# A change to a kernel

A Trainium2 kernel in raw Bass. Each change is traced through the code before it is run; then its result is given, and at the end why.

## The inputs

From the reference program:

~~~python
D_MODEL = 1024
BATCH = 1
SEQ = 256
DEPTH = 2
GRID_W = 64
Q_BLOCK = 128
ROPE_THETA = 10000.0
EPS = 1e-6
MLA_HEADS = 6
MLA_NOPE = 64
MLA_ROPE = 32
MLA_V = 64
MLA_Q_RANK = 256
MLA_KV_RANK = 128
GQA_HEADS = 6
GQA_KV_HEADS = 2
GQA_DIM = 64
GMLP_GROUPS = 4
GMLP_DIM = 64
GMLP_CHUNK = 128
W_A = MLA_HEADS * MLA_V
W_B = GQA_HEADS * GQA_DIM
W_C = GMLP_GROUPS * GMLP_DIM
D_MIX = W_A + W_B + W_C
IN_SPLITS = (MLA_Q_RANK, MLA_KV_RANK, MLA_ROPE, W_B, GQA_KV_HEADS * GQA_DIM, GQA_KV_HEADS * GQA_DIM, 2 * W_C)
D_IN = 1568
MEM_TOKENS = 256
MEM_HEADS = 4
MEM_DIM = 128
D_FF = 2816
CONV_W = 3
CTX_LEN = 256
N_MOD = 9
NA_HEADS = 8
NA_HEAD_DIM = 64
NA_WIDTH = NA_HEADS * NA_HEAD_DIM
NA_KH = 8
NA_KW = 16
POOL_WINDOWS = (2, 4, 8, 16)
POOL_GROUPS = len(POOL_WINDOWS)
POOL_WIDTH = D_MODEL - NA_WIDTH
POOL_GROUP_DIM = POOL_WIDTH // POOL_GROUPS
EVEN_IN_WIDTH = 3 * NA_WIDTH + POOL_WIDTH
EVEN_MIX_WIDTH = NA_WIDTH + POOL_WIDTH
CONV_WIDTH = D_MODEL
CONV_K = 3
def setup_inputs(seed=0):
    out = dict(first_inputs(seed))
    for name, value in second_inputs(seed + 1).items():
        if name != "x":
            out[name + "_2"] = value
    return out
def setup_inputs(seed=0):
    import zlib
    import numpy as np
    out = dict(_drawn_inputs(seed))
    spreads = {}
    factors = {'gmlp_v_norm': 2.925,
     'gmlp_b_s': 3.085,
     'mem_x_norm': 8.0,
     'mem_kv_norm': 6.295,
     'ffn_conv_b': 6.422,
     'mod_b_2': 3.265,
     'norm_g_2': 4.061,
     'na_rpb_2': 8.0,
     'pool_scale_2': 3.022,
     'final_g_2': 2.83}
    for name, (base, spread) in spreads.items():
        noise = np.random.default_rng([zlib.crc32(name.encode()), seed]).standard_normal(out[name].shape)
        drawn = base * np.exp(spread * noise) if base else spread * noise
        out[name] = jnp.asarray(drawn.astype(out[name].dtype))
    for name, factor in factors.items():
        out[name] = (out[name] * factor).astype(out[name].dtype)
    return out
~~~

## The kernel

This version passes the check below. Parts that the changes do not touch are left out, as marked.

~~~python
from contextlib import ExitStack
import numpy as np
import concourse.bass as bass
from concourse import mybir
F32 = mybir.dt.float32
F32R = mybir.dt.float32r
BF16 = mybir.dt.bfloat16
ALU = mybir.AluOpType
ACT = mybir.ActivationFunctionType
AXX = mybir.AxisListType.X
P, T, D, DEPTH = 128, 256, 1024, 2
KT = D // P
DFF = 2816
NF = DFF // P
NG = NF // 2
TPB = 16
RAW, RING, MODRING = 3, 3, 2
LOOPS = (NG - 1) // 2
# ... lines 19 to 28 stand in the diff
        out += [(f"in{l}", 88), (f"vv{l}", 16), (f"uq{l}", 12), (f"nope{l}", 3), (f"va{l}", 3), (f"pad{l}", 6),
                (f"out{l}", 64), (f"mk{l}", 32), (f"mv{l}", 32), (f"mq{l}", 32), (f"mo{l}", 32), (f"f{l}", 33 * TPB)]
    out += [("ctx", 33 * TPB), ("x0a", 33 * TPB), ("ck", 32), ("cv", 64 - 32), ("eq", 32), ("ek", 32), ("ev", 32), ("eu", 32),
            ("pool", 4), ("padp", 12), ("eo", 64), ("x0b", 33 * TPB), ("x1a", 33 * TPB),
            ("cin", 192), ("co", 64), ("x1b", 33 * TPB)]
    return out
P0, _p = {}, 0
for _name, _n in stage_sizes():
    P0[_name] = _p
    _p += _n
assert _p % TPB == 0
NBLK = _p // TPB
def output_counts():
    out = []
    for l in range(DEPTH):
# ... lines 44 to 46 left out
    out += [("ck", 4), ("cv", 4), ("eq", 4), ("ek", 4), ("ev", 4), ("eu", 4), ("pooled", 4), ("pool", 4), ("natt", 8),
            ("eo", 8), ("cin", 24), ("co", 8)]
    return out
O0, _o = {}, 0
for _name, _n in output_counts():
    O0[_name] = _o
    _o += _n
BLOCK_END, FULL_COUNT = {}, {}
_full = [0] * 4
for _name, _n in output_counts():
    _stage = _name.rstrip("01") if _name[-1] in "01" else _name
    for _j in range(_n):
        _end = None
        if _stage in ("mv", "cv", "ev", "eu"):
            _end = P0[_name] + 16 * (_j // 2 + 1) if _j % 2 else None
        elif _stage in ("in", "out", "mk", "mq", "ck", "eq", "ek", "eo", "cin", "co"):
            _end = P0[_name] + KT * (_j + 1)
        elif _stage == "uq":
            _end = P0[_name] + 2 * (_j + 1)
        elif _stage == "mo":
            _end = P0[_name] + 4 * (_j + 1)
        if _end is not None and _end % TPB == 0:
            BLOCK_END[O0[_name] + _j] = _end // TPB
        else:
            _full[(O0[_name] + _j) % 4] += 1
            FULL_COUNT[O0[_name] + _j] = _full[(O0[_name] + _j) % 4]
NORMS = []
for _l in range(DEPTH):
    NORMS += [(f"mix{_l}", 8, ((0, 8, D),)), (f"c{_l}", 3, ((0, 1, 128), (1, 3, 256))),
              (f"y{_l}", 8, ((0, 3, 384), (3, 6, 384), (6, 8, 256))),
              (f"mem{_l}", 8, ((0, 8, D),)), (f"memx{_l}", 8, ((0, 8, D),)), (f"my{_l}", 4, None), (f"f{_l}", 8, ((0, 8, D),))]
# ... lines 78 to 88 stand in the diff
        + [(f"ng{i}{j}", 8) for i in range(DEPTH) for j in range(3)]
        + [("ps", 4), ("cw", 24), ("mid", 8), ("final", 8), ("mb0", NMOD), ("mb1", NMOD)]):
    PCOL[_name] = _c
    _c += _n
NPAR = _c
CCOL, _c = {}, 0
for _name, _n in (("ident", 128), ("ones", 128), ("bd", 128), ("rot", 128), ("ck", 256), ("sk", 256), ("cg", 256),
                  ("sg", 256), ("eps", 1), ("mask", 64)):
    CCOL[_name] = _c
    _c += _n
NCON = _c
A_QM, A_KM, A_VM, A_QB, A_VB, A_C, A_KP, A_GV, A_U, A_VV, A_RT = 0, 1536, 3072, 3840, 4864, 5120, 5888, 6144, 6400, 6912, 7424
A_MK, A_MV, A_MQ = 0, 1024, 2048
A_Q, A_KL, A_KC, A_VL, A_VC, A_UT, A_BP = 0, 1024, 2048, 3072, 4096, 5120, 6144
# ... lines 103 to 113 stand in the diff
    def __init__(self, eng, sem):
        self.eng, self.sem, self.n, self.i, self.per = eng, sem, 0, None, 0
    def value(self):
        return self.n if self.i is None else self.n + self.i * self.per
    def link(self, ins):
        self.n += 1
        ins.then_inc(self.sem, 1)
        self.eng.wait_ge(self.sem, self.value())
    def enter(self, i, per):
        self.i, self.per, self.start = i, per, self.n
    def leave(self, trips):
        assert self.n - self.start == self.per, (self.n - self.start, self.per)
        self.n = self.start + self.per * trips
        self.i = None
def two_blocks(nc, stream, modstream, x, mem, ctxin, crow, ccrow, params, consts, smallw, smallb, smallg, bpool, rpb, out):
    es = ExitStack()
    with es:
        def sb(name, shape, dt=F32):
            return es.enter_context(nc.sbuf_tensor(name, shape, dt))
        def sem(name):
            return es.enter_context(nc.semaphore(name))
# ... lines 135 to 139 left out
        X = sb("X", [P, KT, T])
# ... lines 141 to 143 left out
        NS = sb("NS", [P, 2, KT, T])
        SQ, TN = NS[:, 0], NS[:, 1]
        Gh = sb("Gh", [P, 4, T], F32R)
        Gl = sb("Gl", [P, 4, T], F32R)
        Y = sb("Y", [P, KT, T])
        PR = sb("PR", [P, 2, 512])
        PT = sb("PT", [P, 4, T])
        STD = PT
        AR = sb("AR", [P, NAR])
# ... lines 153 to 157 left out
        HG = sb("HG", [P, 8])
        MODL = sb("MODL", [P, DEPTH * NMOD])
        MODC = sb("MODC", [P, NMODC])
        MSC = sb("MSC", [P, 2, 8])
# ... lines 162 to 165 left out
        bank = [es.enter_context(nc.psum_tensor(f"bank{b}", [P, 512], F32)) for b in range(8)]
        raw_loaded = [sem(f"raw_loaded{s}") for s in range(RAW)]
        mod_loaded = [sem(f"mod_loaded{s}") for s in range(MODRING)]
        hi_ready, lo_ready, w_used, mod_used = sem("hi_ready"), sem("lo_ready"), sem("w_used"), sem("mod_used")
        full = [sem(f"psum_full{b}") for b in range(4)]
        free = [sem(f"psum_free{b}") for b in range(4)]
        act_step, dve_step = sem("act_step"), sem("dve_step")
        n_sq, n_sum, n_std, n_app, n_hi, n_lo = (sem(s) for s in (
            "norm_squared", "norm_summed", "norm_deviation", "norm_applied", "norm_hi", "norm_lo"))
# ... lines 175 to 181 stand in the diff
            "const_in", "par_in", "x_in", "mem_in", "ctx_in", "c_in", "sw_in", "bp_in", "bias_in", "out_done"))
        c_silu, zeros_ready = sem("c_silu"), sem("zeros_ready")
        evac, qk_std, vv_std, vv_ready, kp_raw, y_half, qk_norm, rope_in = (sem(s) for s in (
            "act_evacuated", "qk_deviation", "vv_deviation", "vv_normed", "kp_raw", "dve_evacuated", "qk_normed", "roped"))
        qk_sq, qk_sum, cx_free, mixed_done, ubuf, out_ready, z_copy, mask_done = (sem(s) for s in (
# ... lines 187 to 190 left out
        def par(name, j=0, n=1):
            return PAR[:, PCOL[name] + j:PCOL[name] + j + n]
# ... lines 193 to 196 left out
        def obank(o):
            return bank[4 + o % 4]
# ... lines 199 to 203 left out
        ident, ones, bdiag, rot = con("ident"), con("ones"), con("bd"), con("rot")
        eps = con("eps", 1)
        KBUF = {"h": (Hh, Hl), "g": (Gh, Gl)}
        def gain(name, t):
            if name in MODULATED:
                return GS[:, t:t + 1]
            return par(name, t)
        MODULATED = {"ctx": (MODC, 0, 0, "ng00"), "x0a": (MODL, 0, 0, "ng00"), "cn": (MODC, 0, 3, "ng01"),
                     "xn": (MODL, 0, 3, "ng01"), "x0b": (MODL, 0, 6, "ng02"), "x1a": (MODL, NMOD, 0, "ng10"),
                     "x1n": (MODL, NMOD, 3, "ng11"), "x1b": (MODL, NMOD, 6, "ng12")}
        MODORD = {n: i for i, n in enumerate(["ctx", "x0a", "cn", "xn", "x0b", "x1a", "x1n", "x1b"])}
        def shift(name, t):
            m, base, j, _ = MODULATED[name]
            return m[:, base + j * 8 + t:base + j * 8 + t + 1]
        def source(name):
            if name.startswith("c") and name[1:].isdigit():
                return ar(A_C, 3)
            if name.startswith("y") or name.startswith("my") or name in ("ey", "oy"):
                return Y[:, :, :]
            if (name.startswith("mem") and not name.startswith("memx")) or name in ("ctx", "cn"):
                return CX[:, :, :]
            return X[:, :, :]
# ... lines 226 to 231 stand in the diff
        def _(sp):
            sp.dma_start(X[:, :, :], x).then_inc(x_in, 16)
            sp.dma_start(CON[:, :], consts).then_inc(const_in, 16)
            sp.dma_start(PAR[:, :], params).then_inc(par_in, 16)
            loaded = 0
            def load(n, i=None, step=0):
                if n >= RAW or i is not None:
                    sp.wait_ge(lo_ready, n - RAW + 1 if i is None else i * PERIT + (n - RAW + 1))
                src = stream[n] if i is None else stream[bass.ds(i * PERIT + n, 1)].rearrange("o p f -> (o p) f")
                sp.dma_start(wraw[:, n % RAW, :], src).then_inc(raw_loaded[n % RAW], 16)
            def load_mod(u, i=None, per=0):
                sp.wait_ge(mod_used, u + 1 if i is None else i * per + (u + 1))
                src = modstream[u] if i is None else modstream[bass.ds(i * per + u, 1)].rearrange("o p f -> (o p) f")
                sp.dma_start(modw[:, u % MODRING, :], src).then_inc(mod_loaded[u % MODRING], 16)
            for f in FFNS:
# ... lines 247 to 249 left out
                per = MODS_PER_IT.get(f, 0)
                with sp.Fori(0, LOOPS) as i:
                    for c in range(2):
                        for k in range(3):
                            load(b0 + 4 + 3 * c + k, i)
                        for k in range(per // 2):
                            load_mod(MOD_START[f] + per // 2 * c + k, i, per)
# ... lines 257 to 263 stand in the diff
        def _(pool):
            pool.dma_start(CX[:, :, :], mem).then_inc(mem_in, 16)
            pool.dma_start(cb[:, 0, :], crow.partition_broadcast(P)).then_inc(c_in, 16)
            pool.dma_start(cb[:, 1, :], ccrow.partition_broadcast(P)).then_inc(c_in, 16)
            for l in range(DEPTH):
                if l:
                    pool.wait_ge(mixed_done, l)
                pool.dma_start(SW[:, 0:512], smallw[l]).then_inc(sw_in, 16)
                pool.dma_start(SW[:, 512:768], smallg[l].partition_broadcast(P)).then_inc(sw_in, 16)
                for g in range(4):
                    r = 64 * (g % 2)
# ... lines 275 to 281 stand in the diff
            pool.wait_ge(n_lo, NTILES["xn"] + 8)
            pool.wait_ge(n_hi, NTILES["xn"] + 8)
            for t in range(2):
                for r in range(2):
                    for h in range(8):
                        src = bass.AP(tensor=rpb.tensor, offset=h * 15 * 128 + (7 - (2 * t + r)) * 128,
                                      ap=[[1, 64], [128, 4], [1, 64]])
                        dst = NS[64 * r:64 * r + 64].rearrange("p a k t -> p (a k) t")[:, 2 * h + t, :] \
                            .rearrange("p (a b) -> p a b", a=4)
                        pool.dma_start(dst, src).then_inc(bias_in, 16)
        @block.tensor
        def _(pe):
            state = {"block": -1}
            def open_block(n, i=None):
                pe.wait_ge(lo_ready, n + 1 if i is None else i * PERIT + (n + 1))
# ... lines 297 to 304 left out
            def three(outp, whl, ahl, start, stop, flip=False, skip=False):
                last = None
                for j, (a, b) in enumerate(((0, 0), (0, 1), (1, 0))):
# ... lines 308 to 311 left out
            def claim(o):
                if o // 4 > 0:
                    pe.wait_ge(free[o % 4], o // 4)
            def wait_h(name, k):
                pe.wait_ge(n_lo, NTILES[name] + k + 1)
            def feature(stage, name, outs, kt, src="h", k0=0, first=0, p=None, o=None):
                hh, hl = KBUF[src]
                p = P0[stage] if p is None else p
                o = O0[stage] if o is None else o
                for m in range(outs):
                    claim(o)
                    for k in range(kt):
# ... lines 324 to 326 left out
                        last = three(obank(o)[:, 0:T], tile_at(p), (hh[:, k0 + k, :], hl[:, k0 + k, :]), k == 0, k == kt - 1)
# ... lines 328 to 332 left out
            def tokens(stage, name, kt, w, src="h", k0=0, p=None, o=None):
                hh, hl = KBUF[src]
                p = P0[stage] if p is None else p
                o = O0[stage] if o is None else o
                for tt in range(2):
                    claim(o + tt)
                for k in range(kt):
# ... lines 340 to 342 left out
                    for tt in range(2):
                        s = slice(tt * P, tt * P + P)
                        last = three(obank(o + tt)[:, 0:w * P], tile_at(p, w),
                                     (hh[:, k0 + k, s], hl[:, k0 + k, s]), k == 0, k == kt - 1, flip=True)
                        if k == kt - 1 and tt == 0:
                            last.then_inc(full[(o + tt) % 4], 1)
                    p += w
                    if p % TPB == 0 and k < kt - 1:
                        last.then_inc(w_used, 1)
# ... lines 352 to 361 stand in the diff
                last = pe.matmul(bank[0][:, 0:P], ZB[:, 0:P], ZB[:, 0:P], start=True, stop=True)
                last.then_inc(w_used, 1)
            def attention(h0, n, o0, keys, single, q_of, k_of, v_of, place):
                nk = keys // P
                def scores(a):
# ... lines 367 to 370 left out
                    for qt in range(2):
                        for kk in range(keys // T):
                            b = bank[qt][:, kk * T:kk * T + T] if single else bank[h % 2][:, qt * T:qt * T + T]
                            last = pe.matmul(b, q_of(a)[:, qt * P:qt * P + P], k_of(a, kk), start=True, stop=True)
                    last.then_inc(s_full, 1)
                def transposes(a):
# ... lines 377 to 381 left out
                    for qt in range(2):
                        for k in range(nk):
                            b = bank[2 + k // 2][:, (k % 2) * T + qt * P:(k % 2) * T + qt * P + P] if single else \
                                bank[2 + h % 2][:, k * T + qt * P:k * T + qt * P + P]
                            src = PR[:, qt, k * P:k * P + P] if single else PR[:, h % 2, qt * T + k * P:qt * T + k * P + P]
                            last = pe.transpose(b, src, ident)
# ... lines 388 to 401 left out
                        transposes(a - 1)
                    if a >= 2:
                        values(a - 2)
            def ffn(name):
                f, b0 = FI[name], P0[name] // TPB
                pe.wait_ge(n_std, NSUMS[name] + 1)
                for b in range(4):
                    pe.matmul(bank[b][:, :], ZB[:, 0:P], ZB[:, :], start=True, stop=False, skip_group_check=True)
                def up(g2, n, i, gval):
                    pe.wait_ge(up_free, gval)
                    for half in range(2):
                        open_block(n + half, i)
                        for ft in range(2):
                            for k in range(KT):
                                if i is None and half == 0 and ft == 0:
                                    wait_h(name, k)
                                last = three(bank[4 + 2 * g2 + half][:, ft * T:ft * T + T],
# ... lines 419 to 421 left out
                def down(g2, n, i, gval, final=False):
                    open_block(n, i)
                    pe.wait_ge(g_lo, gval)
                    for ft in range(2):
                        for m in range(KT):
                            last = three(bank[m // 2][:, T * (m % 2):T * (m % 2) + T], tile_at(n * TPB + ft * KT + m),
                                         (Gh[:, 2 * g2 + ft, :], Gl[:, 2 * g2 + ft, :]), False, final and ft == 1, skip=True)
                    last.then_inc(w_used, 1)
                up(0, b0, None, NG * f + 1)
                with pe.Fori(0, LOOPS) as i:
# ... lines 432 to 435 left out
                down(0, b0 + 32, None, NG * f + NG, final=True)
# ... lines 437 to 546 left out
            for g in range(4):
# ... lines 548 to 550 left out
                pe.wait_ge(y_half, YV("pool_lo", g))
# ... lines 552 to 562 left out
            feature("eo", "ey", 8, KT)
            norm_sum("x0b")
            ffn("x0b")
            norm_sum("x1a")
            ffn("x1a")
            norm_sum("x1n")
            feature("cin", "x1n", 24, KT)
            feature("co", "oy", 8, KT)
            norm_sum("x1b")
            ffn("x1b")
            norm_sum("final")
        @block.scalar
        def _(act):
            chain = Chain(act, act_step)
            st = {"hi": 0, "ev": 0}
            def split_hi(n, i=None):
                slot = n % RAW
                loads = 16 * (n // RAW + 1)
                act.wait_ge(raw_loaded[slot], loads if i is None else i * (16 * PERIT // RAW) + loads)
                if n >= RING:
                    act.wait_ge(w_used, n - RING + 1 if i is None else i * PERIT + (n - RING + 1))
                act.activation(whi[:, n % RING, :], wraw[:, slot, :], ACT.Copy).then_inc(hi_ready, 1)
            def hi_upto(n):
                while st["hi"] <= min(n, NBLK):
# ... lines 587 to 595 stand in the diff
                n, groups = NINFO[name]
                if groups:
                    norm_square(name)
                    norm_rest(name)
                else:
                    plain_hi(name)
            def norm_square(name):
# ... lines 603 to 631 stand in the diff
                source_ready(name)
                for t in range(n):
                    act.activation(hh[:, t, :], Y[:, t, :], ACT.Copy).then_inc(n_hi, 1)
            def evacuate(dst, src, o, block_, func=ACT.Copy, scale=1.0, **kw):
                if block_ is not None:
                    hi_upto(block_ + 2)
                wait_full(act, o)
                act.activation(dst, src, func, scale=scale, **kw).then_inc(free[o % 4], 1)
# ... lines 640 to 643 left out
            def blk(stage, tiles):
                return (P0[stage] + tiles - 1) // TPB
            def attend(h0, n, o0, keys, single):
                nk = keys // P
                for a in range(n + 1):
                    if a < n:
# ... lines 650 to 654 left out
                        for qt in range(2):
                            src = bank[qt][:, :] if single else bank[h % 2][:, qt * T:qt * T + T]
                            dst = PR[:, qt, :] if single else PR[:, h % 2, qt * T:qt * T + T]
# ... lines 658 to 675 left out
            def ffn(name):
# ... lines 677 to 679 left out
                def group(g2, cnt, i, gs, n):
                    def at(m):
                        return cnt + m if i is None else i * 2 + (cnt + m)
                    act.wait_ge(w_used, n + 2 if i is None else i * PERIT + (n + 2))
                    gb, vb = bank[4 + 2 * g2], bank[5 + 2 * g2]
                    if conv:
                        if f or gs:
                            act.wait_ge(g_lo, at(0))
                        for part, (b, buf) in enumerate(((gb, A_CG), (vb, A_CV))):
                            for ft in range(2):
# ... lines 690 to 694 left out
                                last = act.activation(AR[:, buf + ft * T:buf + ft * T + T], b[:, ft * T:ft * T + T],
                                                      ACT.Identity, bias=bb, scale=w)
# ... lines 697 to 700 left out
                def group_end(g2, cnt, i):
                    def at(m):
                        return cnt + m if i is None else i * 2 + (cnt + m)
# ... lines 704 to 709 left out
                    act.activation(Gh[:, 2 * g2:2 * g2 + 2, :].rearrange("p a t -> p (a t)"), AR[:, A_CV:A_CV + 512],
                                   ACT.Copy).then_inc(g_hi, 1)
# ... lines 712 to 714 left out
                with act.Fori(0, LOOPS) as i:
                    for c in range(2):
                        n0 = b0 + 2 + 3 * c
                        split_hi(n0 + 2, i)
                        split_hi(n0 + 3, i)
                        group((1 + c) % 2, NG * f + 1 + c, i, 1 + c, n0)
                        split_hi(n0 + 4, i)
# ... lines 722 to 728 stand in the diff
            act.wait_ge(par_in, 16)
            act.wait_ge(x_in, 16)
            hi_upto(2)
            for l in range(DEPTH):
# ... lines 733 to 752 left out
                for tt in range(2):
                    act.activation(TN[:, 6 + tt, :], VV[:, tt, :], ACT.Square, accum_out=VS[:, tt:tt + 1])
                act.activation(SQ[:, 4:8, :], QB[:, 0:4, :], ACT.Square).then_inc(qk_sq, 1)
                act.wait_ge(qk_sq, l + 1)
                act.activation(VS[:, 2:4], VS[:, 0:2], ACT.Sqrt, bias=eps, scale=1.0 / 256).then_inc(vv_std, 1)
                act.wait_ge(qk_sum, l + 1)
                act.wait_ge(n_lo, NTILES[f"c{l}"] + 3)
# ... lines 760 to 769 left out
                for m in range(3):
# ... lines 771 to 774 left out
                    act.activation(KM[64:128, 2 * m + 1, :], obank(o)[64:128, 0:T], ACT.Copy).then_inc(free[o % 4], 1)
# ... lines 776 to 816 left out
            def feat(stage, buf, scale=1.0, order=lambda v: v):
                for m in range(4):
                    o = O0[stage] + m
                    src = obank(o)[:, 0:T] if order is not backwards else obank(o)[:, 0:T].rearrange("p (r c) -> p r c", r=4)
# ... lines 821 to 834 left out
            for g in range(4):
                o = O0["pooled"] + g
                wait_full(act, o)
                act.activation(Gh[:, g, :], obank(o)[:, 0:T], ACT.Copy).then_inc(g_hi, 1)
                hi_upto(blk("pool", 4) + 2)
            for g in range(4):
                o = O0["pool"] + g
                wait_full(act, o)
                act.activation(Y[:, 4 + g, :], obank(o)[:, 0:T], ACT.Copy, scale=par("ps", g)).then_inc(free[o % 4], 1)
# ... lines 844 to 855 left out
            for t in range(KT):
                o = O0["cin"] + 3 * t + 1
                if t:
                    act.wait_ge(y_half, YV("cin", t - 1))
                hi_upto(blk("cin", 24 * t + 16) + 2)
                wait_full(act, o)
                act.activation(AR[:, A_CG:A_CG + T], obank(o)[:, 0:T], ACT.Copy).then_inc(z_copy, 1)
# ... lines 863 to 868 left out
            norm("x1b")
            ffn("x1b")
            norm("final")
        @block.vector
        def _(dve):
            chain = Chain(dve, dve_step)
            link = chain.link
            st = {"lo": 0, "y": 0}
            fl = lambda v: v.rearrange("p a t -> p (a t)")
            def split_lo(n, i=None):
                dve.wait_ge(hi_ready, n + 1 if i is None else i * PERIT + (n + 1))
                dve.tensor_tensor(wlo[:, n % RING, :], wraw[:, n % RAW, :], whi[:, n % RING, :].bitcast(F32),
                                  ALU.subtract).then_inc(lo_ready, 1)
# ... lines 882 to 885 left out
            def blk(stage, tiles):
                return (P0[stage] + tiles - 1) // TPB
            def norm(name):
                n, groups = NINFO[name]
                src, (hh, hl) = source(name), target(name)
                k = NSUMS[name]
                if groups:
                    if name in MODULATED:
                        modulated_gain(name)
# ... lines 895 to 927 stand in the diff
                                  1.0 if j == 3 else 0.5, None, ALU.mult).then_inc(gain_ready, 1)
            def attend(h0, n, o0, keys, single, put, bias=None):
                for a in range(n + 2):
                    if a < n:
# ... lines 932 to 934 left out
                        if bias is not None:
                            for qt in range(2):
                                last = dve.tensor_tensor(bank[qt][:, 0:T], bank[qt][:, 0:T], bias(a, qt), ALU.add)
                            link(last)
                        if h >= 2:
                            dve.wait_ge(exp_done, h - 1)
                        if single:
                            for qt in range(2):
                                last = dve.tensor_reduce(NM[:, c + qt:c + qt + 1], bank[qt][:, :], AXX, ALU.max, negate=True)
                            last.then_inc(max_ready, 1)
                        else:
                            dve.tensor_reduce(NM[:, c:c + 2], bank[h % 2][:, :].rearrange("p (q k) -> p q k", q=2), AXX,
                                              ALU.max, negate=True).then_inc(max_ready, 1)
                        dve.wait_ge(exp_done, h + 1)
                        link(dve.reciprocal(RI[:, c:c + 2], SM[:, c:c + 2]))
                        for qt in range(2):
                            p = PR[:, qt, :] if single else PR[:, h % 2, qt * T:qt * T + T]
                            last = dve.tensor_scalar(p, p, RI[:, c + qt:c + qt + 1], None, ALU.mult)
                        last.then_inc(prob_ready, 1)
                    if a >= 2:
                        o = o0 + a - 2
                        wait_full(dve, o)
                        dst, rows = put(a - 2)
                        src = obank(o)[rows, 0:T]
                        if single:
                            dst, src = backwards(dst), src.rearrange("p (r c) -> p r c", r=4)
                        dve.tensor_copy(dst, src).then_inc(free[o % 4], 1)
                done()
            def done():
                st["y"] += 1
                dve.tensor_copy(VS[:, 4:5], eps).then_inc(y_half, 1)
                dve.wait_ge(y_half, st["y"])
            def ffn(name):
# ... lines 968 to 970 left out
                per = MODS_PER_IT.get(name, 0)
                lo_upto(b0 + 3)
                def group(g2, cnt, i, gs):
# ... lines 974 to 976 left out
                    if conv:
                        dve.wait_ge(affine, at(1))
                        for tap, (d0, s0) in ((0, (1, 0)), (2, (0, 1))):
                            for part, (b, buf) in enumerate(((gb, A_CG), (vb, A_CV))):
                                for ft in range(2):
                                    col = PCOL[f"conv{l}"] + 4 * (NF * part + ft) + tap + 8 * gs
                                    w = PAR[:, col:col + 1] if i is None else PAR[:, bass.ds(i * 16 + col, 1)]
                                    dst = AR[:, buf + ft * T + d0:buf + ft * T + d0 + T - 1]
                                    last = dve.scalar_tensor_tensor(dst, b[:, ft * T + s0:ft * T + s0 + T - 1], w, dst,
                                                                    ALU.mult, ALU.add)
                            if tap == 0:
                                link(last)
                        last.then_inc(up_free, 1)
                def product(g2, cnt, i, gs):
                    def at(m):
                        return cnt + m if i is None else i * 2 + (cnt + m)
                    vb = bank[5 + 2 * g2]
                    dve.wait_ge(silu_done, at(1))
                    if conv:
                        dve.tensor_tensor(AR[:, A_CV:A_CV + 512], AR[:, A_CG:A_CG + 512], AR[:, A_CV:A_CV + 512],
                                          ALU.mult).then_inc(gate_out, 1)
                    else:
                        dve.wait_ge(g_lo, at(0))
                        dve.tensor_tensor(AR[:, A_CV:A_CV + 512], AR[:, A_CG:A_CG + 512], vb[:, :],
                                          ALU.mult).then_inc(up_free, 1)
                def low(g2, cnt, i):
                    dve.wait_ge(g_hi, GX(name) + cnt + 1 if i is None else i * 2 + (GX(name) + cnt + 1))
                    dve.tensor_tensor(fl(Gl[:, 2 * g2:2 * g2 + 2, :]), AR[:, A_CV:A_CV + 512],
                                      fl(Gh[:, 2 * g2:2 * g2 + 2, :]).bitcast(F32), ALU.subtract).then_inc(g_lo, 1)
                def mods(u, count, i):
                    for k in range(count):
                        uu = u + k
                        ld = 16 * (uu // MODRING + 1)
# ... lines 1010 to 1025 stand in the diff
                product(0, NG * f, None, 0)
                low(0, NG * f, None)
                with dve.Fori(0, LOOPS) as i:
                    chain.enter(i, (2 if conv else 0) + (2 if per else 0))
                    for c in range(2):
# ... lines 1031 to 1040 left out
                        low(g2, NG * f + 1 + c, i)
                        if per:
                            mods(MOD_START[name] + per // 2 * c, per // 2, i)
                    chain.leave(LOOPS)
# ... lines 1045 to 1066 stand in the diff
                    lo_upto(blk(stage, kt * m + kt) + 2)
                    wait_full(dve, o)
# ... lines 1069 to 1079 stand in the diff
            dve.memset(ZB[:, :], 0.0).then_inc(zeros_ready, 1)
            dve.wait_ge(const_in, 16)
            dve.wait_ge(par_in, 16)
            dve.wait_ge(c_silu, 1)
            dve.wait_ge(x_in, 16)
            lo_upto(2)
            for l in range(DEPTH):
# ... lines 1087 to 1094 left out
                link(dve.reciprocal(VS[:, 2:4], VS[:, 2:4]))
                dve.wait_ge(sw_in, 96 * (l + 1))
                for tt in range(2):
                    last = dve.scalar_tensor_tensor(VV[:, tt, :], VV[:, tt, :], VS[:, 2 + tt:3 + tt], SW[:, 512:768],
                                                    ALU.mult, ALU.mult)
# ... lines 1100 to 1102 left out
                link(dve.tensor_tensor(RT[:, 0, :], obank(o)[:, 0:T], con("sk", T), ALU.mult))
                dve.nop().then_inc(free[o % 4], 1)
                link(dve.tensor_tensor(KP[:, 0, :], KP[:, 0, :], con("ck", T), ALU.mult))
# ... lines 1106 to 1113 left out
                dve.tensor_scalar(QB[:, 3, :], QB[:, 3, :], par(f"gk{l}"), None, ALU.mult).then_inc(qk_norm, 1)
# ... lines 1115 to 1122 left out
                dve.nop().then_inc(free[o % 4], 1)
                dve.tensor_tensor(Y[:, 6:8, :], Y[:, 6:8, :], U[:, :, :], ALU.mult).then_inc(mixed_done, 1)
# ... lines 1125 to 1128 left out
                for j in range(2):
# ... lines 1130 to 1133 left out
                    dve.nop().then_inc(free[o % 4], 1)
# ... lines 1135 to 1137 left out
                for j in range(3):
# ... lines 1139 to 1143 left out
                    dve.nop().then_inc(free[o % 4], 1)
# ... lines 1145 to 1150 left out
                dve.nop().then_inc(rope_in, 1)
# ... lines 1152 to 1184 left out
            for g in range(4):
                o = O0["pooled"] + g
                dve.wait_ge(g_hi, NG * 4 + g + 1)
                dve.tensor_tensor(Gl[:, g, :], obank(o)[:, 0:T], Gh[:, g, :].bitcast(F32), ALU.subtract).then_inc(free[o % 4], 1)
# ... lines 1189 to 1195 left out
            BI = NS[:, :, :, :].rearrange("p a k t -> p (a k) t")
            attend(32, 8, O0["natt"], 512, True,
                   lambda a: (Y[64 * (a % 2):64 * (a % 2) + 64, a // 2, :], slice(64 * (a % 2), 64 * (a % 2) + 64)),
                   bias=lambda a, qt: BI[:, 2 * a + qt, :])
# ... lines 1200 to 1207 left out
            for t in range(KT):
# ... lines 1209 to 1211 left out
                dve.nop().then_inc(free[oc % 4], 1)
# ... lines 1213 to 1215 left out
                dve.nop().then_inc(free[ox % 4], 1)
# ... lines 1217 to 1221 left out
                dve.nop().then_inc(free[ob % 4], 1)
# ... lines 1223 to 1229 left out
def weight_blocks(a):
# ... lines 1231 to 1234 left out
    def feature(stage, w, cols, p=None):
# ... lines 1236 to 1315 left out
    cin = a["conv_w_in_2"][0]
# ... lines 1317 to 1395 left out
def kernel(**inputs):
# ... lines 1397 to 1414 left out
    res = nc.dram_tensor("result", (P, KT, T), F32, kind="ExternalOutput").ap()
# ... lines 1416 to 1418 left out
~~~

## The check

Each version is built for the chip and then run in the instruction-level simulator with its race detector on. The run must end, and the outputs must be finite and agree with the reference within bounds. A version can fail by a data race, a semaphore race, a deadlock, NaN or inf, wrong values, a read of memory that it has not written, or a refusal by the build. The simulator fills memory that was never written with NaN and refuses most reads of bytes that still belong to an earlier tile.

## Change 1, to the kernel above

~~~diff
--- before.py
+++ after.py
@@ -19,10 +19,11 @@
 PERIT = 6
 NMOD = 9 * KT
 FFNS = ["f0", "f1", "ctx", "x0a", "x0b", "x1a", "x1b"]
-MODS_PER_IT = {"f0": 8, "f1": 6, "ctx": 6, "x0a": 4, "x0b": 4}
-MODS_AFTER = {"f1": 2, "x0b": 2}
-MOD_START = {"f0": 0, "f1": 40, "ctx": 72, "x0a": 102, "x0b": 122}
-NMODC = 5 * KT
+MODS_PER_IT = {"f0": 2, "f1": 2, "ctx": 4, "x0a": 10, "x0b": 8}
+MODS_AFTER = {"f0": 2, "f1": 2, "ctx": 4, "x0a": 2, "x0b": 4}
+MOD_START = {"f0": 0, "f1": 12, "ctx": 24, "x0a": 48, "x0b": 100}
+MOD_BOTH = ("f0", "f1", "ctx")
+NMODC = 6 * KT
 def stage_sizes():
     out = []
     for l in range(DEPTH):
@@ -78,11 +79,11 @@
 NORMS += [("mid", 8, ((0, 8, D),)), ("ctx", 8, ((0, 8, D),)), ("x0a", 8, ((0, 8, D),)), ("cn", 8, ((0, 8, D),)), ("xn", 8, ((0, 8, D),)),
           ("ey", 8, None), ("x0b", 8, ((0, 8, D),)), ("x1a", 8, ((0, 8, D),)), ("x1n", 8, ((0, 8, D),)), ("oy", 8, None),
           ("x1b", 8, ((0, 8, D),)), ("final", 8, ((0, 8, D),))]
-NK, NSUMS, NTILES = {}, {}, {}
+NSUMS, NTILES, NSQ = {}, {}, {}
 _k = _s = _t = 0
 for _name, _n, _g in NORMS:
-    NK[_name], NSUMS[_name], NTILES[_name] = _k, _s, _t
-    _k, _s, _t = _k + 1, _s + (_g is not None), _t + (0 if _name == "mid" else _n)
+    NSUMS[_name], NTILES[_name], NSQ[_name] = _s, _t, _k
+    _k, _s, _t = _k + (_n if _g else 0), _s + (_g is not None), _t + (0 if _name == "mid" else _n)
 PCOL, _c = {}, 0
 for _name, _n in ([(f"{a}{l}", n) for l in range(DEPTH) for a, n in (
         ("mix", 8), ("c", 3), ("gq", 1), ("gk", 1), ("y", 8), ("mem", 8), ("memx", 8), ("f", 8), ("conv", 4 * 2 * NF))]
@@ -103,11 +104,16 @@
 A_CG, A_CV = 0, 512
 A_Z, A_ZC = 0, 256
 NAR = 8192
+AFTER_FFN = ("mix1", "mid", "ctx", "x0a", "cn", "x1a", "x1n", "final")
+def SUM_BANK(name, g):
+    return (4 if name in AFTER_FFN else 0) + g // 2
+def NAPP(name):
+    return NSQ[name] - (KT if NSQ[name] > NSQ["mid"] else 0)
 NAV = 5
 def EV(l, what):
     return NAV * l + {"c": 1, "gv": 2, "uq": 3, "va": 4, "mq": 5, "eu": 1, "ps": 2}[what]
 def YV(what, j=0):
-    return 4 * DEPTH + {"pool_lo": j + 1, "natt": 5, "eo": 6, "cin": 7 + j, "co": 15}[what]
+    return 2 * DEPTH + {"pool_lo": j + 1, "natt": 5, "cin": 6 + j}[what]
 def GX(ffn):
     return 4 if ffn in ("x0b", "x1a", "x1b") else 0
 class Chain:
@@ -175,7 +181,7 @@
         gain_ready = sem("gain_ready")
         up_free, affine, silu_done, gate_out, g_hi, g_lo = (sem(s) for s in (
             "up_read", "conv_centre", "silu_done", "gate_out", "g_hi", "g_lo"))
-        down_read = sem("down_read")
+        res_tile = sem("residual_tile")
         s_full, max_ready, exp_done, prob_ready, pt_full, pt_copied = (sem(s) for s in (
             "scores_full", "max_ready", "exp_done", "prob_ready", "pt_full", "pt_copied"))
         const_in, par_in, x_in, mem_in, ctx_in, c_in, sw_in, bp_in, bias_in, out_done = (sem(s) for s in (
@@ -226,6 +232,9 @@
         def target(name):
             return KBUF["g"] if name.startswith("c") and name[1:].isdigit() else KBUF["h"]
         NINFO = {n: (t, g) for n, t, g in NORMS}
+        UPDATES = ["out0", "mo0", "f0", "out1", "mo1", "f1", "mid", "ctx", "x0a", "eo", "x0b", "x1a", "co", "x1b"]
+        UPDATED = {"memx0": "out0", "f0": "mo0", "mix1": "f0", "memx1": "out1", "f1": "mo1", "mid": "f1", "x0a": "mid",
+                   "cn": "ctx", "xn": "x0a", "x0b": "eo", "x1a": "x0b", "x1n": "x1a", "x1b": "co", "final": "x1b"}
         FI = {n: i for i, n in enumerate(FFNS)}
         block = es.enter_context(nc.Block())
         @block.sync
@@ -257,7 +266,7 @@
                 for k in range(MODS_AFTER.get(f, 0)):
                     load_mod(MOD_START[f] + per * LOOPS + k)
                 loaded = b0 + 34
-            sp.wait_ge(out_ready, 1)
+            sp.wait_ge(n_app, NAPP("final") + KT)
             sp.dma_start(out, SQ).then_inc(out_done, 16)
             sp.wait_ge(out_done, 16)
         @block.gpsimd
@@ -275,7 +284,7 @@
                     pool.dma_start(SW[r:r + 64, 768 + 128 * (g // 2):896 + 128 * (g // 2)],
                                    smallb[l, g].partition_broadcast(64)).then_inc(sw_in, 16)
             pool.wait_ge(n_hi, NTILES["mem1"] + 8)
-            pool.wait_ge(n_app, NSUMS["mem1"] + 1)
+            pool.wait_ge(n_app, NAPP("mem1") + 8)
             pool.dma_start(CX[:, :, :], ctxin).then_inc(ctx_in, 16)
             pool.wait_ge(n_lo, NTILES["f1"] + 8)
             pool.dma_start(AR[:, A_BP:A_BP + 2048], bpool).then_inc(bp_in, 16)
@@ -352,10 +361,10 @@
                 last.then_inc(w_used if p % TPB == 0 else full[(o + 1) % 4], 1)
             def norm_sum(name):
                 n, groups = NINFO[name]
-                pe.wait_ge(n_sq, NSUMS[name] + 1)
                 for g, (a, b, _) in enumerate(groups):
                     for t in range(a, b):
-                        last = pe.matmul(bank[g // 2][:, T * (g % 2):T * (g % 2) + T], ones, SQ[:, t, :],
+                        pe.wait_ge(n_sq, NSQ[name] + t + 1)
+                        last = pe.matmul(bank[SUM_BANK(name, g)][:, T * (g % 2):T * (g % 2) + T], ones, SQ[:, t, :],
                                          start=(t == a), stop=(t == b - 1))
                 last.then_inc(n_sum, 1)
             def skip_pad(p):
@@ -587,9 +596,9 @@
                     split_hi(st["hi"])
                     st["hi"] += 1
             def source_ready(name):
-                marks = {"ey": YV("natt"), "oy": YV("cin", KT - 1), "x0b": YV("eo"), "x1b": YV("co")}
+                marks = {"ey": YV("natt"), "oy": YV("cin", KT - 1)}
                 for l in range(DEPTH):
-                    marks.update({f"y{l}": 4 * l + 1, f"memx{l}": 4 * l + 2, f"my{l}": 4 * l + 3, f"f{l}": 4 * l + 4})
+                    marks.update({f"y{l}": 2 * l + 1, f"my{l}": 2 * l + 2})
                 if name in marks:
                     act.wait_ge(y_half, marks[name])
             def norm(name):
@@ -603,29 +612,31 @@
                 n, groups = NINFO[name]
                 src = source(name)
                 source_ready(name)
-                if NTILES[name]:
-                    act.wait_ge(n_lo, NTILES[name])
-                act.activation(SQ[:, 0:n, :], src[:, 0:n, :], ACT.Square).then_inc(n_sq, 1)
+                if NSUMS[name]:
+                    act.wait_ge(n_sum, NSUMS[name])
+                for t in range(n):
+                    if name in UPDATED:
+                        act.wait_ge(res_tile, KT * UPDATES.index(UPDATED[name]) + t + 1)
+                    act.activation(SQ[:, t, :], src[:, t, :], ACT.Square).then_inc(n_sq, 1)
             def norm_rest(name):
                 n, groups = NINFO[name]
                 hh, _ = target(name)
                 k = NSUMS[name]
                 act.wait_ge(n_sum, k + 1)
                 for g, (a, b, width) in enumerate(groups):
-                    last = act.activation(STD[:, g, :], bank[g // 2][:, T * (g % 2):T * (g % 2) + T], ACT.Sqrt,
+                    last = act.activation(STD[:, g, :], bank[SUM_BANK(name, g)][:, T * (g % 2):T * (g % 2) + T], ACT.Sqrt,
                                           bias=eps, scale=1.0 / width)
                 last.then_inc(n_std, 1)
-                act.wait_ge(n_app, k + 1)
                 if name in ("mid", "final"):
                     return
                 if name in MODULATED:
                     act.wait_ge(gain_ready, MODORD[name] + 1)
                 for t in range(n):
+                    act.wait_ge(n_app, NAPP(name) + t + 1)
                     if name in MODULATED:
-                        act.activation(hh[:, t, :], TN[:, t, :], ACT.Identity, bias=shift(name, t),
-                                       scale=gain(name, t)).then_inc(n_hi, 1)
+                        act.activation(hh[:, t, :], TN[:, t, :], ACT.Identity, bias=shift(name, t)).then_inc(n_hi, 1)
                     else:
-                        act.activation(hh[:, t, :], TN[:, t, :], ACT.Copy, scale=gain(name, t)).then_inc(n_hi, 1)
+                        act.activation(hh[:, t, :], TN[:, t, :], ACT.Copy).then_inc(n_hi, 1)
             def plain_hi(name):
                 n, _ = NINFO[name]
                 hh, _ = target(name)
@@ -722,7 +733,6 @@
                         group_end((1 + c) % 2, NG * f + 1 + c, i)
                 st["hi"] = b0 + 34
                 hi_upto(b0 + 35)
-                act.wait_ge(down_read, f + 1)
             act.wait_ge(c_in, 32)
             act.activation(cb[:, :, :], cb[:, :, :], ACT.Silu).then_inc(c_silu, 1)
             act.wait_ge(const_in, 16)
@@ -895,33 +905,42 @@
                     dve.wait_ge(n_std, k + 1)
                     ng = len(groups)
                     link(dve.reciprocal(STD[:, 0:ng, :], STD[:, 0:ng, :]))
-                    for g, (a, b, _) in enumerate(groups):
-                        last = dve.tensor_tensor(TN[:, a:b, :], src[:, a:b, :],
-                                                 STD[:, g:g + 1, :].to_broadcast([P, b - a, T]), ALU.mult)
-                    last.then_inc(n_app, 1)
-                    dve.wait_ge(n_app, k + 1)
-                    if name == "mid":
+                    if NTILES[name]:
+                        dve.wait_ge(n_lo, NTILES[name])
+                    group_of = {t: g for g, (a, b, _) in enumerate(groups) for t in range(a, b)}
+                    def apply(t):
+                        rstd = STD[:, group_of[t], :]
+                        if name in ("mid", "final"):
+                            dst, done_ = (X, res_tile) if name == "mid" else (SQ, n_app)
+                        else:
+                            dst, done_ = TN, n_app
+                        dve.scalar_tensor_tensor(dst[:, t, :], src[:, t, :], gain(name, t), rstd, ALU.mult,
+                                                 ALU.mult).then_inc(done_, 1)
+                    def low(t):
+                        dve.wait_ge(n_hi, NTILES[name] + t + 1)
+                        if name in MODULATED:
+                            dve.scalar_tensor_tensor(hl[:, t, :], TN[:, t, :], shift(name, t), hh[:, t, :].bitcast(F32),
+                                                     ALU.add, ALU.subtract).then_inc(n_lo, 1)
+                        else:
+                            dve.tensor_tensor(hl[:, t, :], TN[:, t, :], hh[:, t, :].bitcast(F32),
+                                              ALU.subtract).then_inc(n_lo, 1)
+                    if name in ("mid", "final"):
                         for t in range(n):
-                            last = dve.tensor_scalar(X[:, t, :], TN[:, t, :], gain(name, t), None, ALU.mult)
-                        link(last)
+                            apply(t)
                         return
-                    for t in range(n):
-                        if name in MODULATED:
-                            last = dve.tensor_scalar(SQ[:, t, :], TN[:, t, :], gain(name, t), shift(name, t), ALU.mult, ALU.add)
-                        else:
-                            last = dve.tensor_scalar(SQ[:, t, :], TN[:, t, :], gain(name, t), None, ALU.mult)
-                    if name == "final":
-                        last.then_inc(out_ready, 1)
-                        return
-                    link(last)
-                    exact = SQ
-                else:
-                    exact = Y
+                    for t in range(n + 2):
+                        if t < n:
+                            apply(t)
+                        if t >= 2:
+                            low(t - 2)
+                    return
                 for t in range(n):
                     dve.wait_ge(n_hi, NTILES[name] + t + 1)
-                    dve.tensor_tensor(hl[:, t, :], exact[:, t, :], hh[:, t, :].bitcast(F32), ALU.subtract).then_inc(n_lo, 1)
+                    dve.tensor_tensor(hl[:, t, :], Y[:, t, :], hh[:, t, :].bitcast(F32), ALU.subtract).then_inc(n_lo, 1)
             def modulated_gain(name):
                 m, base, j, g = MODULATED[name]
+                if name in UPDATED:
+                    dve.wait_ge(res_tile, KT * (UPDATES.index(UPDATED[name]) + 1))
                 link(dve.scalar_tensor_tensor(GS[:, :], m[:, base + 8 * (j + 1):base + 8 * (j + 2)], 1.0, par(g, 0, 8),
                                               ALU.add, ALU.mult))
                 dve.tensor_scalar(HG[:, :], m[:, base + 8 * (j + 2):base + 8 * (j + 3)] if name != "cn" else GS[:, :],
@@ -1010,16 +1029,18 @@
                         dve.wait_ge(mod_loaded[uu % MODRING], ld if i is None else i * (16 * per // MODRING) + ld)
                         slot = modw[:, uu % MODRING, :]
                         sc = PR[:, :, :].rearrange("p a k -> p (a k)")
-                        if name == "f0":
+                        if name in MOD_BOTH:
                             dve.wait_ge(mod_used, uu + MODRING if i is None else i * per + (uu + MODRING))
                             dve.tensor_tensor_reduce(sc, slot, cb[:, 1, :], 1.0, 0.0, ALU.mult, ALU.add, MSC[:, 1, k:k + 1])
                         dve.tensor_tensor_reduce(slot, slot, cb[:, 0, :], 1.0, 0.0, ALU.mult, ALU.add,
                                                  MSC[:, 0, k:k + 1]).then_inc(mod_used, 1)
                     dve.wait_ge(mod_used, u + count + MODRING if i is None else i * per + (u + count + MODRING))
                     if i is None:
+                        if name in MOD_BOTH:
+                            dve.tensor_copy(MODC[:, u:u + count], MSC[:, 1, 0:count])
                         link(dve.tensor_copy(MODL[:, u:u + count], MSC[:, 0, 0:count]))
                     else:
-                        if name == "f0":
+                        if name in MOD_BOTH:
                             dve.tensor_copy(MODC[:, bass.ds(i * per + u, count)], MSC[:, 1, 0:count])
                         link(dve.tensor_copy(MODL[:, bass.ds(i * per + u, count)], MSC[:, 0, 0:count]))
                 group(0, NG * f, None, 0)
@@ -1045,22 +1066,22 @@
                 st["lo"] = b0 + 34
                 if name in MODS_AFTER:
                     mods(MOD_START[name] + per * LOOPS, MODS_AFTER[name], None)
-                if name == "f1":
-                    dve.tensor_tensor(MODC[:, :], MODC[:, :], par("mb0", 0, NMODC), ALU.add)
-                    link(dve.tensor_tensor(MODL[:, 0:NMOD], MODL[:, 0:NMOD], par("mb0", 0, NMOD), ALU.add))
-                if name == "x0b":
-                    link(dve.tensor_tensor(MODL[:, NMOD:2 * NMOD], MODL[:, NMOD:2 * NMOD], par("mb1", 0, NMOD), ALU.add))
+                if name in ("f1", "ctx", "x0a", "x0b"):
+                    u = 0 if name == "f1" else MOD_START[name]
+                    e = MOD_START[name] + per * LOOPS + MODS_AFTER[name]
+                    if name in MOD_BOTH:
+                        dve.tensor_tensor(MODC[:, u:e], MODC[:, u:e], par("mb0", u, e - u), ALU.add)
+                    link(dve.tensor_tensor(MODL[:, u:e], MODL[:, u:e], par("mb0", u, e - u), ALU.add))
                 lo_upto(b0 + 35)
                 res = CX if name == "ctx" else X
                 dve.wait_ge(w_used, b0 + 33)
                 for m in range(KT):
                     b = bank[m // 2][:, T * (m % 2):T * (m % 2) + T]
                     if conv:
-                        last = dve.tensor_tensor(res[:, m, :], res[:, m, :], b, ALU.add)
+                        dve.tensor_tensor(res[:, m, :], res[:, m, :], b, ALU.add).then_inc(res_tile, 1)
                     else:
-                        last = dve.scalar_tensor_tensor(res[:, m, :], b, HG[:, m:m + 1], res[:, m, :], ALU.mult, ALU.add)
-                last.then_inc(down_read, 1)
-                dve.wait_ge(down_read, f + 1)
+                        dve.scalar_tensor_tensor(res[:, m, :], b, HG[:, m:m + 1], res[:, m, :], ALU.mult,
+                                                 ALU.add).then_inc(res_tile, 1)
             def residual(stage, kt, gated=False):
                 for m in range(KT):
                     o = O0[stage] + m
@@ -1069,11 +1090,16 @@
                     b = obank(o)[:, 0:T]
                     if gated:
                         dve.scalar_tensor_tensor(X[:, m, :], b, HG[:, m:m + 1], X[:, m, :], ALU.mult,
-                                                 ALU.add).then_inc(free[o % 4], 1)
+                                                 ALU.add).then_inc(res_tile, 1)
                     else:
-                        dve.tensor_tensor(X[:, m, :], X[:, m, :], b, ALU.add).then_inc(free[o % 4], 1)
+                        dve.tensor_tensor(X[:, m, :], X[:, m, :], b, ALU.add).then_inc(res_tile, 1)
+                    if m < KT - 4:
+                        dve.wait_ge(res_tile, KT * UPDATES.index(stage) + m + 1)
+                        dve.nop().then_inc(free[o % 4], 1)
+                dve.wait_ge(res_tile, KT * UPDATES.index(stage) + KT)
+                for m in range(KT - 4, KT):
+                    dve.nop().then_inc(free[(O0[stage] + m) % 4], 1)
                 lo_upto(blk(stage, kt * KT) + 3)
-                done()
             dve.memset(VS[:, 0:1], 0.0).then_inc(up_free, 1)
             for j in range(MODRING):
                 dve.memset(VS[:, 1 + j:2 + j], 0.0).then_inc(mod_used, 1)
~~~

### Trace

**Step 1. Hunks, in order.**
- Constants: mod schedule per FFN, new `MOD_BOTH`, `NMODC` 40 to 48.
- Norm tables: `NK` goes, `NSQ` is a running count of squared tiles.
- `SUM_BANK` (bank 4 after an FFN, else 0), `NAPP`, `YV` renumbered.
- `down_read` becomes `res_tile`; `UPDATES`/`UPDATED` map norms to residual updates.
- SP waits `n_app` before the store of `SQ`; Pool waits `n_app` per tile.
- PE `norm_sum`: a wait per tile, new bank.
- ACT: new marks, per-tile squares after `n_sum`, per-tile `n_app` waits, no gain scale, no `down_read` wait.
- DVE: norm fused into `apply`/`low` through `TN`; mid writes `X`, final `SQ`.
- DVE mods: both conditionings for three FFNs, biases by range.
- DVE FFN residual and `residual`: `res_tile` per tile, `free` by nop, no trailing `done()`.

**Step 2. Do the mod ranges tile?** `NG` = 11, so `LOOPS` = 5. f0 covers 2·5+2 = 12 (0..11), f1 12..23, ctx 4·5+4 = 24 (24..47), x0a 10·5+2 = 52 (48..99), x0b 8·5+4 = 44 (100..143). The total is 144 = 2·72. `MODC` needs 48 columns and has 48. Count 5 fits `MSC`'s 8. Consumers: ctx and x0a use columns 0..23 (complete after f1); cn and xn use 24..47 (after ctx); x0b uses 48..71 and x1a 72..95 (after x0a); x1n and x1b use 96..143 (after x0b). The bias `par("mb0", 48, 52)` runs from `mb0` into `mb1`, which `PCOL` places next to it. This is consistent.

**Step 3. Can five mod loads on two slots block SP?** `load_mod` u waits `mod_used` u+1; two initial increments make that the release of block u-2. In x0a at c = 0, SP loads three raw blocks first, then mods 48, 49, and stalls on 50 until DVE consumes 48. DVE reaches `mods` after work that needs blocks up to b0+6, already loaded. After the loop the raw blocks reach b0+33, and DVE's tail mods need no later one. No cycle is found.

**Step 4. Counts.** `n_sq` rises once per tile for grouped norms, matching `NSQ`. `n_app` skips mid's eight, and `NAPP` subtracts `KT` exactly for norms after mid. `res_tile` gets 8 per entry of `UPDATES`; mid is index 6, giving 49..56. `y_half` loses two `done()` calls per layer, so `2 * DEPTH` and marks 2l+1, 2l+2 agree; with eo's call gone, cin begins at 6+j.

**Step 5. The apply/low pipeline.** DVE issues apply(0), apply(1), apply(2), low(0). Low(0) waits for `n_hi`, which ACT gives after `n_app` tile 0, already issued. The last trips do low(6) and low(7). In the norms DVE rewrites `TN` only after `dve.wait_ge(n_lo, NTILES[name])`, which implies ACT's reads too. ACT's scratch write to `TN[:, 6 + tt, :]` follows the evacuation of VV, whose matmuls waited for all mix low tiles. That closes it.

**Step 6. SQ.** Squares wait `n_sum` of the previous norm, so PE has read the old tiles. In the norms DVE no longer writes `SQ` except in final, after `n_std`, which follows PE's sum. The Pool bias DMA waits for xn's `n_lo`, later than xn's sum. It is ordered.

**Step 7. The residual's free.** For m = 0..3 DVE waits `res_tile` for tile m, then a nop raises `free`. The last four are released after tile 8. The tile wait stands ahead of every nop, so a sequencer-only increment is safe, and PE's ring of four banks gets its claims.

**Step 8. STD across mid.** The old ACT code ran `act.wait_ge(n_app, k + 1)` before returning for mid. The new one raises `n_std` and returns. DVE then does the reciprocal of `STD[:, 0]` and eight applies that read it. ACT goes on to ctx, which is not in `UPDATED` and whose source is `CX`: squares after mid's `n_sum`, PE sums into bank 4, then ACT's `activation(STD[:, g, :], ...)` with g = 0. Does anything hold that write until mid's applies end? PE waits only `n_sq`; ACT waits only `n_sum`; `gain_ready` and `n_app` come after the Sqrt. Weight blocks do not help: DVE's `lo_upto(b0 + 35)` ran in f1 before the residual. Nothing printed orders ACT's write of `STD[:, 0]` after DVE's reads. Lines between the two norms are left out; the printed chain leaves it open.

**Step 9. Banks 0..3 after the ctx FFN.** Removed waits: ACT's and DVE's on `down_read`. DVE's residual for ctx does `CX += HG * bank[m // 2]`, eight tiles, raising `res_tile` 57..64. The next norm is x0a on `X`, with `UPDATED["x0a"]` = "mid", so its squares need at most 56, met long before. ACT may therefore square, PE sum in bank 4, ACT take the Sqrt and raise `n_std`. PE's `ffn("x0a")` then waits `n_std` alone and issues the zeroing `pe.matmul(bank[b][:, :], ZB...)` on banks 0..3 with no wait on `res_tile`. Does ACT's `hi_upto(b0 + 35)` close it? It needs `w_used` b0+33, the very mark that starts DVE's residual, and `lo_ready` values raised before that residual. So the residual reads and the zero writes run unordered. The Trainium skill's PSUM page says two engines on one bank and quadrant collide; even without an overlap in time, no semaphore orders them.

**Step 10. Elsewhere.** After f0, f1, x0a, x0b, x1a the next norm's squares wait for that FFN's eight `res_tile` marks, so banks 0..3 are drained: cn names ctx, mid names f1. Only ctx followed by x0a skips its own FFN. `modulated_gain` for x0a overwrites `HG` after the ctx residual, behind the `link` wait on its `GS` instruction.

**Step 11. Weighing.** Counts, schedule and ring hold. Two orderings went with the removed waits: mid's `STD` reads against ctx's Sqrt (met first) and the ctx residual's reads of banks 0..3 against x0a's zeroing. Both are missing happens-before edges whatever the timing, so the race detector is expected to report a data race. A left-out line could close one, but the printed chain for the second is nearly complete.

Verdict before the run: it fails with a data race (chance of passing: 8 in 100).

### Result

The version failed with a data race.

~~~text
RaceCondition: Single-core race (core 0)
WRITE(PT) without proper synchronization with prior op READ(PT) which is DVE instruction #964, but this WRITE is only synchronized with DVE instructions through #955.
Prior Instruction I-12974 : DVE TensorScalarPtr out=[dt.float32@X_set+1792:[[2048, 128], [1, 256]]] in=[dt.float32@X_set+1792:[[2048, 128], [1, 256]], dt.float32@PAR_set+525:[[678, 128], [1, 1]], dt.float32@PT_set:[[1024, 128], [1, 256]]] op0=AluOpType.mult reverse0=False op1=AluOpType.mult reverse1=False apply_transpose=False is_tensor_scalar_addr=False is_scalar_tensor_tensor=True is_tensor_tensor_scan=False negate_second_output=False  update:S[residual_tile]++1
Current Instruction I-10490 : ACT Activation wait:S[norm_summed]>=14 out=[dt.float32@PT_set:[[1024, 128], [1, 256]]] in=[dt.float32@bank4_set:[[512, 128], [1, 256]], dt.float32@CON_set+1536:[[1601, 128], [1, 1]], 0.0009765625, 0] func=ActivationFunctionType.Sqrt  update:S[norm_deviation]++1
~~~

## Trying a fix

Step 8 found this fault: DVE #964 is a mid apply reading `PT` (alias `STD`) and writing `X`, while ACT's ctx Sqrt overwrites it after `norm_summed` 14, ordered only through #955. Step 9's ctx residual race is mended as well, by mapping x0a to ctx.

~~~diff
--- before.py
+++ after.py
@@ -234,5 +234,5 @@
         NINFO = {n: (t, g) for n, t, g in NORMS}
         UPDATES = ["out0", "mo0", "f0", "out1", "mo1", "f1", "mid", "ctx", "x0a", "eo", "x0b", "x1a", "co", "x1b"]
-        UPDATED = {"memx0": "out0", "f0": "mo0", "mix1": "f0", "memx1": "out1", "f1": "mo1", "mid": "f1", "x0a": "mid",
+        UPDATED = {"memx0": "out0", "f0": "mo0", "mix1": "f0", "memx1": "out1", "f1": "mo1", "mid": "f1", "x0a": "ctx",
                    "cn": "ctx", "xn": "x0a", "x0b": "eo", "x1a": "x0b", "x1n": "x1a", "x1b": "co", "final": "x1b"}
         FI = {n: i for i, n in enumerate(FFNS)}
@@ -628,4 +628,6 @@
                                           bias=eps, scale=1.0 / width)
                 last.then_inc(n_std, 1)
+                if name == "mid":
+                    act.wait_ge(res_tile, KT * (UPDATES.index(name) + 1))
                 if name in ("mid", "final"):
                     return
~~~

ACT's wait for `res_tile` 56 puts ctx's Sqrt after all eight mid reads. For x0a, marks 57 to 64 also cover mid's writes of `X` and hold the squares, hence `n_std` and PE's zeroing, behind the ctx residual. DVE needs nothing from ACT beyond `n_std` and already issued splits, so a deadlock is unlikely. A race or a wrong value in left-out lines, hidden until now, is the main risk. Chance of passing: 80 in 100.

The patched version passed the check.

The pass confirms that the patch cures the reported race; the ctx residual edge had no failing run of its own, so that hunk is not proven, and the patched version was not run on a chip. It orders more than needed: ACT's wait stands ahead of ctx's squares, which touch neither `X` nor `STD`, so their overlap with mid's applies is given up. x0a's squares wait likewise for the ctx residual.

## Why change 1 failed

The deciding rule, from the Trainium skill's architecture page, is that engines run in parallel unless a semaphore orders them, and that unsynced concurrent access is a real hazard. Before the change, mid's `act.wait_ge(n_app, k + 1)` kept ACT off `STD` until the reads had ended. A chip could thus compute `X` from a wrong deviation; whether the timings overlap is not run.

The trace in hindsight. Step 8 decided it, on the same two accesses as the message.

Step 10 is false for x0a: "the next norm's squares wait for that FFN's eight `res_tile` marks". The norm listed after x0a is cn, which names ctx (57 to 64); x0a's own marks are 65 to 72, awaited by xn. Its "Only ctx followed by x0a skips its own FFN" falls with it. cn sums in bank 4, so the printed lines show no harm.

Step 5's VV claim rests on left-out lines. Step 9's missing edge is closed in the patched version; the failing run did not report it.

To carry over. When a change drops a whole-step wait in favour of per-tile marks, list every buffer and PSUM bank the old wait guarded. For each, find the next conflicting access by another engine and the semaphore wait that still orders it after the guarded accesses. A next step that reads another source is one place where the per-tile marks may not cover them.
